# A change to a kernel

A Trainium2 kernel in Tile. Each change is traced through the code before it is run; then its result is given, and at the end why.

## The inputs

From the reference program:

~~~python
D_MODEL = 1024
BATCH = 1
SEQ = 256
DEPTH = 2
GRID_W = 64
CTX_LEN = 256
MLSTM_HEADS = 4
MLSTM_HEAD_DIM = D_MODEL // MLSTM_HEADS
D_MLSTM = MLSTM_HEADS * MLSTM_HEAD_DIM
MLSTM_CHUNK = 64
QK_CONV = 5
N_GATES = 2 * 2 * MLSTM_HEADS
FOURIER_GROUPS = 4
D_FOURIER = D_MODEL
FOURIER_GROUP_DIM = D_FOURIER // FOURIER_GROUPS
D_CONV = D_MODEL
DW_KERNEL = 31
D_FF = 2816
N_BRANCH = 3
D_BRANCH = D_MODEL
ALPHA = (2 * DEPTH) ** 0.25
BETA = (8 * DEPTH) ** -0.25
LN_EPS = 1e-5
IN_SIZES = (D_MLSTM, D_MLSTM, D_MLSTM, N_GATES, D_MLSTM, D_FOURIER, D_CONV, D_CONV, N_BRANCH * D_MODEL)
N_IN = sum(IN_SIZES)
N_QKVG = 3 * D_MLSTM + N_GATES
kernel_name = "hybrid_mlstm_fnet_conformer_prefix_dit"
_drawn_inputs = setup_inputs
def setup_inputs(seed: int = 0) -> dict:
    key = jax.random.key(seed)
    ks = jax.random.split(key, 24)
    nrm = lambda k, s: jax.random.normal(k, s, dtype=jnp.float32)
    i_bias = 0.1 * nrm(ks[10], (DEPTH, 2, 1, MLSTM_HEADS))
    f_bias = jnp.linspace(3.0, 6.0, MLSTM_HEADS, dtype=jnp.float32) + 0.1 * nrm(ks[11], (DEPTH, 2, 1, MLSTM_HEADS))
    return {
        "x": nrm(ks[0], (BATCH, SEQ, D_MODEL)),
        "c": nrm(ks[1], (BATCH, D_MODEL)),
        "ctx": nrm(ks[2], (BATCH, CTX_LEN, D_MODEL)),
        "c_ctx": nrm(ks[3], (D_MODEL,)),
        "w_ada": nrm(ks[4], (DEPTH, D_MODEL, 9 * D_MODEL)) * (0.5 * D_MODEL ** -0.5),
        "b_ada": 0.02 * nrm(ks[5], (DEPTH, 9 * D_MODEL)),
        "ln_g": 1.0 + 0.02 * nrm(ks[6], (DEPTH, 3, D_MODEL)),
        "ln_b": 0.02 * nrm(ks[7], (DEPTH, 3, D_MODEL)),
        "ffn_w1": nrm(ks[8], (DEPTH, 2, D_MODEL, D_FF)) * D_MODEL ** -0.5,
        "ffn_w3": nrm(ks[9], (DEPTH, 2, D_MODEL, D_FF)) * D_MODEL ** -0.5,
        "ffn_w2": nrm(ks[12], (DEPTH, 2, D_FF, D_MODEL)) * (D_FF ** -0.5 * BETA),
        "w_in": nrm(ks[13], (DEPTH, D_MODEL, N_IN)) * D_MODEL ** -0.5,
        "b_gates": jnp.concatenate([i_bias, f_bias], axis=2).reshape(DEPTH, N_GATES),
        "qk_conv_w": nrm(ks[14], (DEPTH, QK_CONV, 2 * D_MLSTM)) * QK_CONV ** -0.5,
        "mh_norm_g": 1.0 + 0.02 * nrm(ks[15], (DEPTH, D_MLSTM)),
        "dw_w": nrm(ks[16], (DEPTH, DW_KERNEL, D_CONV)) * DW_KERNEL ** -0.5,
        "dw_b": 0.02 * nrm(ks[17], (DEPTH, D_CONV)),
        "conv_norm_g": 1.0 + 0.02 * nrm(ks[18], (DEPTH, D_CONV)),
        "conv_norm_b": 0.02 * nrm(ks[19], (DEPTH, D_CONV)),
        "w_branch": nrm(ks[20], (DEPTH, N_BRANCH, D_BRANCH, D_MODEL)) * D_BRANCH ** -0.5,
        "w_out": nrm(ks[21], (DEPTH, D_MODEL, D_MODEL)) * (D_MODEL ** -0.5 * BETA),
    }
def setup_inputs(seed=0):
    import zlib
    import numpy as np
    out = dict(_drawn_inputs(seed))
    spreads = {}
    factors = {'ctx': 2.706,
     'c_ctx': 3.442,
     'b_ada': 5.534,
     'mh_norm_g': 49.999,
     'dw_b': 8.0,
     'conv_norm_g': 38.649,
     'conv_norm_b': 36.773}
    for name, (base, spread) in spreads.items():
        noise = np.random.default_rng([zlib.crc32(name.encode()), seed]).standard_normal(out[name].shape)
        drawn = base * np.exp(spread * noise) if base else spread * noise
        out[name] = jnp.asarray(drawn.astype(out[name].dtype))
    for name, factor in factors.items():
        out[name] = (out[name] * factor).astype(out[name].dtype)
    return out
~~~

## The kernel

This version passes the check below. Parts that the changes do not touch are left out, as marked.

~~~python
import math
from contextlib import ExitStack
import numpy as np
import concourse.bass as bass
from concourse import mybir
F32 = mybir.dt.float32
F32R = mybir.dt.float32r
AF = mybir.ActivationFunctionType
ALU = mybir.AluOpType
PSUM = bass.MemoryType.PSUM
L = 2
P = 128
D = 1024
KT = 8
TX = 256
NH = 4
DH = 256
FF = 2816
FT = 22
GROUPS = [range(0, 6), range(6, 14), range(14, 22)]
QKC = 5
DWC = 31
ALPHA = (2 * L) ** 0.25
EPS = 1e-5
GRID_W = 64
C_ADA = 0
C_LNG = 72
C_LNB = 96
C_QK = 120
C_MH = 200
C_DW = 208
C_DWB = 456
C_CNG = 464
C_CNB = 472
C_BG = 480
NPC = 481
T_Q, T_K, T_O, T_F, T_CV, T_CG, T_MG = 0, 8, 16, 24, 32, 40, 48
NST = 72
XR = slice(0, TX)
CR = slice(TX, 2 * TX)
def hybrid_kernel(tc, x, ctx, pos, cc, wada, pcol, w1, w3, w2a, w2b, wst, wv, wg, wbr, wout, dfc, dft, idn, lnrow, out):
    nc = tc.nc
    es = ExitStack()
    cst = es.enter_context(tc.tile_pool(name="cst", bufs=1))
    wp = es.enter_context(tc.tile_pool(name="wp", bufs=4))
    sp = es.enter_context(tc.tile_pool(name="sp", bufs=1))
    sm = es.enter_context(tc.tile_pool(name="sm", bufs=1))
    mmp = es.enter_context(tc.tile_pool(name="mmp", bufs=4, space=PSUM))
    atp = es.enter_context(tc.tile_pool(name="atp", bufs=4, space=PSUM))
    drp = es.enter_context(tc.tile_pool(name="drp", bufs=1, space=bass.MemoryType.DRAM))
    cnt = [0]
    def nm(s):
        cnt[0] += 1
        return f"{s}_{cnt[0]}"
    def slot(name, w=512, dt=F32):
        return sp.tile([P, 516], dt, tag="S", bufs=NS, name=nm(name))[:, :w]
    def pair(name, T):
        if T <= 256:
            t = slot(name, 512, F32R)
            return t[:, 0:T], t[:, 256:256 + T]
        return slot(name + "H", T, F32R), slot(name + "L", T, F32R)
    def aslot(name, w=512, dt=F32):
        return sp.tile([P, 516], dt, tag="A", bufs=NA, name=nm(name))[:, :w]
    def apair(name, T):
        if T <= 256:
            t = aslot(name, 512, F32R)
            return t[:, 0:T], t[:, 256:256 + T]
        return aslot(name + "H", T, F32R), aslot(name + "L", T, F32R)
    def own(name, bufs, w=512, full=512):
        return sp.tile([P, full], F32, tag=name, bufs=bufs, name=nm(name))[:, :w]
    def small(name, w, bufs=1):
        return sm.tile([P, w], F32, tag=name, bufs=bufs, name=nm(name))
    def bank(pool, name):
        return pool.tile([P, 512], F32, tag="ps", name=nm(name))
    act = nc.scalar.activation
    V = nc.vector
    PE = nc.tensor
    ident = cst.tile([P, P], F32, name="ident")
    nc.sync.dma_start(out=ident, in_=idn)
    sc = cst.tile([P, KT, 32], F32, name="sc")
    cct = cst.tile([P, KT, 2], F32, name="cct")
    nc.sync.dma_start(out=cct, in_=cc)
    pc = cst.tile([P, L, NPC], F32, name="pc")
    pw = aslot("pw", 272).rearrange("p (k c) -> p k c", k=4)
    onem = cst.tile([P, P], F32, name="onem")
    nc.gpsimd.memset(onem, 1.0 / D)
    ones = cst.tile([P, TX], F32, name="ones")
    nc.gpsimd.memset(ones, 1.0)
    mhalf = cst.tile([P, 8], F32, name="mhalf")
    nc.gpsimd.memset(mhalf, -0.5)
    nc.gpsimd.memset(sc, 0.0)
    act(sc[:, :, 0:2], cct, AF.Silu)
    pick = cst.tile([P, 2, 32], F32, name="pick")
    nc.gpsimd.memset(pick, 0.0)
    for s in range(2):
        nc.gpsimd.memset(pick[:, s, s:s + 1], 1.0)
    RT = cst.tile([P, 512], F32, name="RT")
    RM = cst.tile([P, 512], F32, name="RM")
    RMh = cst.tile([P, 512], F32R, name="RMh")
    RMl = cst.tile([P, 512], F32R, name="RMl")
    identr = cst.tile([P, P], F32R, name="identr")
    V.tensor_copy(identr, ident)
    me = cst.tile([P, 2], F32, name="me")
    nc.gpsimd.memset(RT, 0.0)
    nc.gpsimd.memset(RM, 0.0)
    nc.gpsimd.memset(me, 0.0)
    ada = [cst.tile([P, 9, 2, KT], F32, name=f"ada{l}") for l in range(L)]
    mod = [cst.tile([P, 3, 2, 2, KT], F32, name=f"mod{l}") for l in range(L)]
    lng = cst.tile([P, L, 2, 24], F32, name="lng")
    qkw = cst.tile([P, L, 80], F32, name="qkw")
    dww = cst.tile([P, L, 256], F32, name="dww")
    mhg = cst.tile([P, L, KT], F32, name="mhg")
    def col(l, c):
        return pc[:, l, c:c + 1]
    def prep_params():
        for l in range(L):
            V.tensor_scalar(lng[:, l, 0, :], pc[:, l, C_LNG:C_LNG + 24], ALPHA, None, op0=ALU.mult)
            V.tensor_scalar(lng[:, l, 1, :], pc[:, l, C_LNB:C_LNB + 24], ALPHA, None, op0=ALU.mult)
            V.tensor_copy(qkw[:, l, 0:40], pc[:, l, C_QK:C_QK + 40])
            V.tensor_scalar(qkw[:, l, 40:80], pc[:, l, C_QK + 40:C_QK + 80], DH ** -0.5, None, op0=ALU.mult)
            V.tensor_scalar(dww[:, l, 0:248], pc[:, l, C_DW:C_DW + 248], 0.5, None, op0=ALU.mult)
            V.tensor_scalar(mhg[:, l, :], pc[:, l, C_MH:C_MH + 8], 0.5, None, op0=ALU.mult)
    queue = []
    busy = [False]
    def bg(n):
        if busy[0]:
            return
        busy[0] = True
        while n > 0 and queue:
            try:
                next(queue[0])
                n -= 1
            except StopIteration:
                queue.pop(0)
        busy[0] = False
    def flush():
        while queue:
            bg(1)
    rate = [0.0]
    debt = [0.0]
    def tick():
        debt[0] += rate[0]
        n = int(debt[0])
        debt[0] -= n
        bg(n)
    def wchunk(src, w=1024):
        tick()
        with tc.high_priority(offset=PRE):
            raw = wp.tile([P, 1024], F32, tag="raw", bufs=NR, name=nm("raw"))[:, :w]
            nc.sync.dma_start(out=raw, in_=src)
            hi = wp.tile([P, 1024], F32R, tag="hi", bufs=NW, name=nm("whi"))[:, :w]
            lo = wp.tile([P, 1024], F32R, tag="lo", bufs=NW, name=nm("wlo"))[:, :w]
            act(hi, raw, AF.Copy)
            V.tensor_tensor(lo, raw, hi.bitcast(F32), op=ALU.subtract)
        return hi, lo
    def split_into(h, l, src):
        act(h, src, AF.Copy)
        V.tensor_tensor(l, src, h.bitcast(F32), op=ALU.subtract)
    def mm3(ps, W, X, ks, cs, first=True, last=True):
        n = len(ks)
        for i, kt in enumerate(ks):
            wh = W[0][:, i * P:(i + 1) * P]
            wl = W[1][:, i * P:(i + 1) * P]
            xh, xl = X[kt][0][:, cs], X[kt][1][:, cs]
            PE.matmul(ps, wh, xh, start=first and i == 0, stop=False)
            PE.matmul(ps, wh, xl, start=False, stop=False)
            PE.matmul(ps, wl, xh, start=False, stop=last and i == n - 1)
    def proj(tiles, X, nk, T, halves):
        parts = [XR, CR] if halves and T == 512 else [slice(0, T)]
        for r in parts:
            for ps, W, *x_only in tiles:
                if r == XR or not any(x_only):
                    mm3(ps[:, r], W, X, range(nk), r)
    def streams(T):
        return [(0, XR)] if T == TX else [(0, XR), (1, CR)]
    def ada_job(l, v):
        ss = range(1 if l == L - 1 and v > 4 else 2)
        for half in range(2):
            accs = [own("acc", 2) for _ in ss]
            for kt in range(0, KT, 2):
                raw = wp.tile([P, 1024], F32, tag="raw", bufs=NR, name=nm("araw"))
                nc.sync.dma_start(out=raw.rearrange("p (k c) -> p k c", k=2),
                                  in_=wada[l, kt * P:(kt + 2) * P, v * D + 512 * half:v * D + 512 * half + 512]
                                  .rearrange("(k p) c -> p k c", k=2))
                for k in range(2):
                    w = raw[:, 512 * k:512 * k + 512]
                    for s in ss:
                        c = sc[:, kt + k, s:s + 1]
                        if kt + k == 0:
                            V.tensor_scalar(accs[s], w, c, None, op0=ALU.mult)
                        else:
                            V.scalar_tensor_tensor(accs[s], w, c, accs[s], op0=ALU.mult, op1=ALU.add)
                yield
            ps = bank(atp, "adaps")
            for s in ss:
                for j in range(4):
                    PE.matmul(ps[32 * j:32 * j + 32, 0:P], pick[:, s, :], accs[s][:, j * P:(j + 1) * P],
                              start=s == 0, stop=s == ss[-1])
            rows = own("adar", 1, P, P)
            act(rows, ps[:, 0:P], AF.Copy)
            pt = bank(atp, "adat")
            PE.transpose(pt[:, 0:P], rows, ident)
            view = pt[:, 0:P].rearrange("p (j q) -> p j q", j=4)
# ... lines 204 to 208 left out
        if kind == 2 and sub != 1:
            V.tensor_scalar(ada[l][:, v, 0:len(ss), :], ada[l][:, v, 0:len(ss), :], 0.5, None, op0=ALU.mult)
        if kind == 1:
            for s in ss:
                sh, scl = ada[l][:, v - 1, s, :], ada[l][:, v, s, :]
                A, B = mod[l][:, sub, 0, s, :], mod[l][:, sub, 1, s, :]
# ... lines 215 to 223 left out
    def need(l, *vs):
        while any((l, v) not in ready_ada for v in vs):
            bg(1)
    def modcol(l, sub, which, s, dt):
        need(l, 3 * sub, 3 * sub + 1)
        return mod[l][:, sub, which, s, dt:dt + 1]
    def gatecol(l, sub, s, dt):
        need(l, 3 * sub + 2)
        return ada[l][:, 3 * sub + 2, s, dt:dt + 1]
    class Norm:
        def __init__(self):
            self.acc = {}
            self.rest = {0: [], 1: []}
        def add(self, s, y, late=False):
            if late:
                q = own("sq", 2, 256, 256)
                act(q, y, AF.Square)
                self.rest[s].append((y[:, 0:P], y[:, P:2 * P], q[:, 0:P], q[:, P:2 * P]))
                return
            if s not in self.acc:
# ... lines 244 to 251 left out
            V.tensor_tensor(a[:, 256:512], a[:, 256:512], q, op=ALU.add)
        def token_stats(self, s, pool=atp, center=None):
            ps = bank(pool, "lnps")
            for j in range(4):
# ... lines 256 to 263 left out
            rr = small("lnrr", 4, 2)
            nc.gpsimd.tensor_tensor(rr[:, 0:2], red, mhalf[:, 0:2], op=ALU.pow)
            if center:
                center(st)
# ... lines 268 to 270 left out
        def stats(self, s):
            rr = self.token_stats(s)
            pb = bank(atp, "lnb")
            for j in range(4):
                PE.matmul(pb[:, j * P:(j + 1) * P], rr[:, j:j + 1].to_broadcast([P, P]), ident, start=True, stop=True)
            bc = own("lnbc", 2)
            act(bc, pb, AF.Copy)
            return bc
    def norm_tile(bc, y):
        V.tensor_tensor(y, y, bc[:, 0:256], op=ALU.mult)
        V.tensor_tensor(y, y, bc[:, 256:512], op=ALU.add)
    def new_operand(T):
        return [pair("op", T) for _ in range(KT)]
    def modulate(src, U, dt, l, sub, s, r):
        u = own("u", 3, 256, 256)
        act(u, src, AF.Identity, scale=modcol(l, sub, 0, s, dt), bias=modcol(l, sub, 1, s, dt))
        split_into(U[dt][0][:, r], U[dt][1][:, r], u)
    def ln_close(bc, s, r, ys, nxt, U):
        for dt in range(KT):
            y = ys[dt][:, r]
            norm_tile(bc, y)
            modulate(y, U, dt, nxt[0], nxt[1], s, r)
    later = []
    def rescale(ys, l, j):
        for dt in range(KT):
            y = ys[dt]
            act(y, y, AF.Identity, scale=lng[:, l, 0, 8 * j + dt:8 * j + dt + 1],
                bias=lng[:, l, 1, 8 * j + dt:8 * j + dt + 1])
    def run_later():
        while later:
            later.pop(0)()
    class Output:
        def __init__(self):
            self.rows = []
            for n in range(4):
                t = aslot("lnrow")
                nc.sync.dma_start(out=t, in_=lnrow[:, n, :])
                self.rows.append(t)
            self.ps = [[bank(atp, "outps") for _ in range(2)] for _ in range(2)]
        def add(self, dt, y, g):
            c = dt % 4 * P
            yg = own("u", 3, 256, 256)
            act(yg, y, AF.Copy, scale=g)
            for tt in range(2):
                PE.transpose(self.ps[dt // 4][tt][:, c:c + P], yg[:, tt * P:(tt + 1) * P], ident)
        def finish(self, N):
            cent = {}
            def center(st):
                nm_ = small("nmean", 2)
                V.tensor_scalar(nm_, st[:, 0:2], -1.0, None, op0=ALU.mult)
                for hf in range(2):
                    for tt in range(2):
                        cent[hf, tt] = o = aslot("outs")
                        V.scalar_tensor_tensor(o, self.rows[hf], nm_[:, tt:tt + 1], self.ps[hf][tt],
                                               op0=ALU.mult, op1=ALU.add)
# ... lines 326 to 331 left out
    def residual(ps, ys, dt, l, sub, s, r, psr):
        V.scalar_tensor_tensor(ys[dt][:, r], ps[:, psr], gatecol(l, sub, s, dt), ys[dt][:, r],
                               op0=ALU.mult, op1=ALU.add)
    def closing(ys, l, sub, T, get_chunk, X, ks, nxt):
        N = Norm()
        O = Output() if nxt is None else None
        tail = TAIL if T == 512 else 0
        U = None
        for dt in range(KT - tail):
            ps = bank(mmp, "clo")
            mm3(ps[:, 0:T], get_chunk(dt), X, ks, slice(0, T))
            for s, r in streams(T):
                residual(ps, ys, dt, l, sub, s, r, r)
                N.add(s, ys[dt][:, r], T == TX and dt == KT - 1)
            if O and dt:
                O.add(dt - 1, ys[dt - 1], col(l, C_LNG + 8 * sub + dt - 1))
        bcs = {}
        if tail:
            W = {dt: get_chunk(dt) for dt in range(KT - tail, KT)}
            for s, r in streams(T):
                for dt in range(KT - tail, KT):
                    ps = bank(mmp, "clo")
                    mm3(ps[:, 0:256], W[dt], X, ks, r)
                    residual(ps, ys, dt, l, sub, s, r, slice(0, 256))
                    N.add(s, ys[dt][:, r], s == 0 and dt == KT - 1)
                bcs[s] = N.stats(s)
        if O:
            O.add(KT - 1, ys[KT - 1], col(l, C_LNG + 8 * sub + KT - 1))
            O.finish(N)
            return None
        U = new_operand(T)
        for s, r in streams(T):
            ln_close(bcs[s] if s in bcs else N.stats(s), s, r, ys, nxt, U)
        later.append(lambda y=ys: rescale(y, l, sub))
        return U
    def ffn(l, i, X, ys, T, nxt):
        sub = 2 * i
        G = {}
        def gated(fts, halves=False):
            tiles = []
            for ft in fts:
                for n, w in enumerate((w1, w3)):
                    W = ready[ft][n] if ft in ready else wchunk(w[l, i, ft])
                    tiles.append((bank(mmp, "ffps"), W))
                ready.pop(ft, None)
            proj(tiles, X, KT, T, halves)
            for n, ft in enumerate(fts):
                p1, p3 = tiles[2 * n][0], tiles[2 * n + 1][0]
                sg = aslot("sg", T)
                act(sg, p1[:, 0:T], AF.Silu)
                V.tensor_tensor(sg, p3[:, 0:T], sg, op=ALU.mult)
                G[ft] = pair("g", T) if T == TX else (aslot("gh", T, F32R), slot("gl", T, F32R))
                split_into(G[ft][0], G[ft][1], sg)
        gated([0, 1], not ready)
        run_later()
        for ft in range(2, 7):
            gated([ft])
        for gi, grp in enumerate(GROUPS):
            def chunk(dt):
                if gi == 0:
                    return wchunk(w2a[l, i, dt], 768)
                return wchunk(w2b[l, i, gi - 1, dt])
            if gi == 2:
                flush()
                U = closing(ys, l, sub, T, chunk, G, list(grp), nxt)
                break
            for dt in range(KT):
                ps = bank(mmp, "w2ps")
                mm3(ps[:, 0:T], chunk(dt), G, list(grp), slice(0, T))
                for s, r in streams(T):
                    residual(ps, ys, dt, l, sub, s, r, r)
            for ft in grp:
                del G[ft]
            for ft in range(grp[-1] + 2, min(grp[-1] + 10, FT)):
                gated([ft])
        return U
    def conv_taps(dst, src, wcols, n, T):
        dv = dst.rearrange("p (s t) -> p s t", t=TX)
        sv = src.rearrange("p (s t) -> p s t", t=TX)
        for j in range(n):
            o = j - n // 2
            if o == 0:
                continue
            a, b = max(0, -o), TX - max(0, o)
            V.scalar_tensor_tensor(dv[:, :, a:b], sv[:, :, a + o:b + o], wcols[:, j:j + 1], dv[:, :, a:b],
                                   op0=ALU.mult, op1=ALU.add)
            yield
    def mixer(l, X, ys, nxt):
        TQ = 512 if l == 0 else TX
        last = l == L - 1
        hs = drp.tile([KT, P, TQ], F32, name=f"hs{l}")
        cs = drp.tile([KT, P, TQ], F32, name=f"cs{l}")
        pg = bank(mmp, "gps")
        first = [(pg, wchunk(wg[l]))]
        early = {}
        for t in (T_K, T_K + 1, T_Q):
            early[t] = bank(atp, "qk")
            first.append((early[t], wchunk(wst[l, t]), t == T_Q and last))
        proj(first, X, KT, 512, True)
        (restore,) = later
        del later[:]
        for dt in range(KT):
            nc.sync.dma_start(out=hs[dt], in_=ys[dt][:, 0:TQ])
        gs = aslot("gs")
        act(gs, pg, AF.Identity, bias=col(l, C_BG))
# ... lines 437 to 440 left out
        act(lf, lf, AF.Ln, bias=ones[:, 0:1])
        V.tensor_scalar(mn, gs, 0.0, None, op0=ALU.min)
        V.tensor_tensor(lf, mn, lf, op=ALU.subtract)
        RF = aslot("RF")
        for s, r in ((1, CR), (0, XR)):
            for d in range(2):
                q = 64 * d
                def rev(ap):
                    return ap[:, ::-1] if d else ap
                V.tensor_tensor_scan(rev(RF[q:q + 4, r]), ones[q + 32:q + 36, :], rev(lf[q + 32:q + 36, r]), 0.0,
                                     op0=ALU.mult, op1=ALU.add)
                V.tensor_tensor(RT[q:q + 4, r], gs[q:q + 4, r], RF[q:q + 4, r], op=ALU.subtract)
                V.tensor_tensor_scan(rev(RM[q:q + 4, r]), rev(RT[q:q + 4, r]), rev(RT[q:q + 4, r]),
                                     0.0 if s else me[q:q + 4, 0:1], op0=ALU.max, op1=ALU.max)
                V.tensor_tensor(RT[q + 32:q + 36, r], RF[q:q + 4, r], RM[q:q + 4, r], op=ALU.add)
                if s:
                    e = r.start if d else r.stop - 1
                    V.tensor_tensor(me[q:q + 4, 0:1], RF[q:q + 4, e:e + 1], RM[q:q + 4, e:e + 1], op=ALU.add)
                    V.tensor_copy(me[q:q + 4, 1:2], RF[q:q + 4, e:e + 1])
        pt = bank(atp, "gt")
        for tt in range(4):
            PE.transpose(pt[:, tt * P:(tt + 1) * P], RT[:, tt * P:(tt + 1) * P], ident)
# ... lines 463 to 466 left out
        act(enm, pv[:, :, :, 32:36], AF.Exp, scale=-1.0)
        split_into(RMh, RMl, RM)
        E = small("E", 8)
        idv = ident.rearrange("p (d q) -> p d q", d=2)[:, :, 0:4]
        V.tensor_scalar(E.rearrange("p (d h) -> p d h", d=2), idv, me[:, 1:2], None, op0=ALU.mult)
        pe = bank(atp, "pe")
        PE.matmul(pe[:, 0:8], ones[:, 0:P], E, start=True, stop=True)
        fend = small("fend", 8)
# ... lines 475 to 478 left out
        NC = Norm()
        def conv_job(dt):
# ... lines 481 to 495 left out
            for s, r in streams(TQ):
                NC.add(s, y[:, r])
            nc.sync.dma_start(out=cs[dt], in_=y)
            yield
        for dt in range(KT):
            queue.append(conv_job(dt))
        rate[0] = (RC1 if last else RC0) / 100
        Ha = [slot("ha", TQ) for _ in range(KT)]
        Vt = {}
        def qk_tile(t, tile, T):
            if t + tile in early:
                ps = early.pop(t + tile)
            else:
                ps = bank(mmp, "qk")
                proj([(ps, wchunk(wst[l, t + tile]))], X, KT, T, False)
            o = slot("qk", T)
            w = qkw[:, l, 5 * (t + tile):5 * (t + tile) + 5]
            act(o, ps[:, 0:T], AF.Identity, scale=w[:, 2:3])
            for _ in conv_taps(o, ps[:, 0:T], w, QKC, T):
                pass
            return o
        def v_pair(hp):
            Ws = [wchunk(wv[l, hp, c]) for c in range(4)]
            for t0 in (0, 2):
                pss = [bank(mmp, "v") for _ in range(2)]
                for kt in range(KT):
                    wh, wl = (w[:, (kt % 2) * 512:(kt % 2) * 512 + 512] for w in Ws[kt // 2])
                    for ps, tt in zip(pss, (t0, t0 + 1)):
                        xh, xl = (a[:, tt * P:(tt + 1) * P] for a in X[kt])
                        PE.matmul(ps, xh, wh, start=kt == 0, stop=False)
                        PE.matmul(ps, xh, wl, start=False, stop=False)
                        PE.matmul(ps, xl, wh, start=False, stop=kt == KT - 1)
                for ps, tt in zip(pss, (t0, t0 + 1)):
                    v = slot("v", 516)
                    vv = v.rearrange("p (h e) -> p h e", h=2)
                    act(vv[:, :, 0:256], ps.rearrange("p (h e) -> p h e", h=2), AF.Copy)
                    V.tensor_scalar(vv[:, :, 256:258], vv[:, :, 0:2], 1.0, 1.0, op0=ALU.min, op1=ALU.max)
                    Vt[2 * hp, tt] = v[:, 0:257]
                    Vt[2 * hp + 1, tt] = v[:, 258:515]
        lay = [[(0, 0, 256), (256, 128, 128)], [(0, 0, 128), (128, 0, 256)]]
        def weigh(h, s, qT, kT):
            c0 = TX * s
            def scores(k0):
                ps = bank(atp, "pS")
                for st in range(2):
                    for kt in range(2):
                        PE.matmul(ps[:, st * 256:(st + 1) * 256], kT[kt][:, k0 + st * P:k0 + (st + 1) * P],
                                  qT[kt][:, c0:c0 + 256], start=kt == 0, stop=kt == 1)
                return ps
            pS = scores(c0)
            pC = scores(TX) if s == 0 else None
            Pm, Pc = [], []
            for d in range(2):
                pb = bank(atp, "pb")
                one = identr[:, 64 * d + h:64 * d + h + 1].to_broadcast([P, P])
                PE.matmul(pb[:, 0:256], one, RMh[:, c0:c0 + 256], start=True, stop=False)
                PE.matmul(pb[:, 0:256], one, RMl[:, c0:c0 + 256], start=False, stop=True)
                if s == 0:
# ... lines 554 to 557 left out
                    V.tensor_tensor(w, pC, w, op=ALU.mult)
                    Pc.append(w)
                pm = aslot("pm", 384)
                for st, (c, t, n) in enumerate(lay[d]):
                    act(pm[:, c:c + n], pb[:, t:t + n], AF.Exp, scale=-1.0, bias=acol[:, 2 * s + st, d, h:h + 1])
                    dc = c + (st * P - t)
                    sgn = -1 if d else 1
                    nc.gpsimd.affine_select(pm[:, dc:dc + P], pm[:, dc:dc + P], pattern=[[sgn, P]],
                                            compare_op=ALU.is_ge, fill=0.0, base=0, channel_multiplier=-sgn)
                    V.tensor_tensor(pm[:, c:c + n], pS[:, st * 256 + t:st * 256 + t + n], pm[:, c:c + n], op=ALU.mult)
                Pm.append(pm)
            return Pm, Pc
        def values(h, s, Pm, Pc):
            hh = aslot("hh")
            for tt in range(2):
                ho = hh[:, tt * 256:(tt + 1) * 256]
                rc = small("rc", 2, 4)
                for d in range(2):
                    pn = bank(atp, "pn")
                    terms = []
                    for st, (c, t, n) in enumerate(lay[d]):
                        if t <= tt * P < t + n:
                            cc_ = c + tt * P - t
                            terms.append((Pm[d][:, cc_:cc_ + P], Vt[h, 2 * s + st]))
                    if s == 0:
                        for st in range(2):
                            terms.append((Pc[d][:, st * 256 + tt * P:st * 256 + (tt + 1) * P], Vt[h, 2 + st]))
                    for n, (a, b) in enumerate(terms):
                        PE.matmul(pn[:, 0:257], a, b, start=n == 0, stop=n == len(terms) - 1)
                    act(rc[:, d:d + 1], pn[:, 256:257], AF.Abs)
                    V.tensor_scalar(rc[:, d:d + 1], rc[:, d:d + 1], enm[:, 2 * s + tt, d, h:h + 1], None, op0=ALU.max)
                    V.reciprocal(rc[:, d:d + 1], rc[:, d:d + 1])
                    if d == 0:
                        act(ho, pn[:, 0:256], AF.Copy, scale=rc[:, 0:1])
                    else:
                        V.scalar_tensor_tensor(ho, pn[:, 0:256], rc[:, 1:2], ho, op0=ALU.mult, op1=ALU.add)
# ... lines 594 to 597 left out
                rs = small("rs", 2, 4)
                V.tensor_scalar(rs[:, 0:1], mv[:, 1:2], EPS, None, op0=ALU.add)
                nc.gpsimd.tensor_tensor(rs[:, 1:2], rs[:, 0:1], mhalf[:, 0:1], op=ALU.pow)
                V.tensor_scalar(ho, ho, mv[:, 0:1], rs[:, 1:2], op0=ALU.subtract, op1=ALU.mult)
            return hh
        def gated_heads(h, s, hh, so):
            c0 = TX * s
            pT = bank(atp, "pT")
            for vt in range(2):
                for tt in range(2):
                    PE.transpose(pT[:, vt * 256 + tt * P:vt * 256 + tt * P + P],
                                 hh[:, tt * 256 + vt * P:tt * 256 + vt * P + P], ident)
            for vt in range(2):
                V.tensor_tensor(Ha[2 * h + vt][:, c0:c0 + 256], pT[:, vt * 256:(vt + 1) * 256],
                                so[vt][:, c0:c0 + 256], op=ALU.mult)
        gates = {}
        def gate_ahead(b, dt):
            pm_ = bank(mmp, "mg")
            proj([(pm_, wchunk(wst[l, T_MG + 8 * b + dt]))], X, KT, TQ, False)
            gates[b, dt] = th = aslot("th", TQ)
            act(th, pm_[:, 0:TQ], AF.Tanh, scale=0.5)
        done = []
        kTs = {}
        def keys(h):
            if h < NH and h not in kTs:
                kTs[h] = [qk_tile(T_K, 2 * h + i, 512) for i in range(2)]
        for h in range(NH):
# ... lines 625 to 635 left out
            for i in range(2):
                dt = 2 * h + i
                ps = bank(mmp, "o")
                proj([(ps, wchunk(wst[l, T_O + dt]))], X, KT, TQ, False)
                o = slot("so", TQ)
                act(o, ps[:, 0:TQ], AF.Tanh, scale=0.5)
                act(o, o, AF.Identity, scale=mhg[:, l, dt:dt + 1], bias=mhg[:, l, dt:dt + 1])
                so.append(o)
            for n in order:
                done.append((h, n, values(h, n, *pw_.pop(n)), so))
        for dt in range(LA0):
            gate_ahead(0, dt)
        while done:
            gated_heads(*done.pop(0))
        merged = [None] * KT
        def branch(b, H, at=None, do=None):
            for dt in range(KT):
                if dt == at:
                    do()
                if (b, dt) not in gates:
                    gate_ahead(b, dt)
                th = gates.pop((b, dt))
                pb_ = bank(mmp, "br")
                proj([(pb_, wchunk(wbr[l, b, dt]))], H, KT, TQ, False)
                if b == 0:
                    merged[dt] = slot("mrg", TQ)
                    V.scalar_tensor_tensor(merged[dt], th, 1.0, pb_[:, 0:TQ], op0=ALU.add, op1=ALU.mult)
                else:
                    V.scalar_tensor_tensor(th, th, 1.0, pb_[:, 0:TQ], op0=ALU.add, op1=ALU.mult)
                    V.tensor_tensor(merged[dt], merged[dt], th, op=ALU.add)
        def operand_of(src):
            U = []
            for dt in range(KT):
                U.append(pair("op", TQ))
                split_into(U[dt][0], U[dt][1], src[dt])
            return U
        def table(src, w):
            raw = aslot("tabr", w)
            nc.sync.dma_start(out=raw, in_=src)
            t = (aslot("tabh", w, F32R), aslot("tabl", w, F32R))
            split_into(t[0], t[1], raw)
            return t
        chan = table(dfc, 512)
        time = [table(dft[:, k, :], 516) for k in range(2)]
        branch(0, operand_of(Ha))
        del Ha
        mid = small("mid", 16)
        midr = [sm.tile([P, 16], F32R, tag=t, bufs=1, name=nm(t)) for t in ("midh", "midl")]
        Hb = [None] * KT
        def groups(g):
            fT = []
            for i in range(2):
                ps = bank(mmp, "f")
                proj([(ps, wchunk(wst[l, T_F + 2 * g + i]))], X, KT, TQ, False)
                f = apair("f", TQ)
                split_into(f[0], f[1], ps[:, 0:TQ])
                fT.append(f)
            return fT
        def over_channels(g, s, fT):
            pq = []
            ps = bank(atp, "pq")
            for tt in range(2):
                o = ps[:, tt * 256:(tt + 1) * 256]
                for ct in range(2):
                    fh, fl = (a[:, s * TX + tt * P:s * TX + (tt + 1) * P] for a in fT[ct])
                    ch, cl = (a[:, ct * 256:(ct + 1) * 256] for a in chan)
                    PE.matmul(o, fh, ch, start=ct == 0, stop=False)
                    PE.matmul(o, fh, cl, start=False, stop=False)
                    PE.matmul(o, fl, ch, start=False, stop=ct == 1)
            for tt in range(2):
                o = ps[:, tt * 256:(tt + 1) * 256]
                t = aslot("pq", 512, F32R)
                hi, lo = t[:, 0:256], t[:, 256:512]
                V.tensor_copy(mid[:, (2 * s + tt) * 4 + g:(2 * s + tt) * 4 + g + 1], o[:, P:P + 1])
                act(hi[:, 0:P], o[:, 0:P], AF.Copy)
                act(hi[:, P:256], o[:, P:256], AF.Copy, scale=-1.0)
                V.tensor_tensor(lo[:, 0:P], o[:, 0:P], hi[:, 0:P].bitcast(F32), op=ALU.subtract)
                V.scalar_tensor_tensor(lo[:, P:256], o[:, P:256], -1.0, hi[:, P:256].bitcast(F32),
                                       op0=ALU.mult, op1=ALU.subtract)
                z = t.bitcast(F32).rearrange("p (a b) -> p a b", a=2)[:, :, P:P + 1]
                nc.gpsimd.memset(z, 0.0)
                pq.append((hi, lo))
            return pq
        def over_time(g, s, r, pq):
            ps = bank(atp, "hb")[:, 0:TX + 2]
            n = 0
            for tt in range(2):
                for part in range(2):
                    ph, pl = (a[:, part * P:(part + 1) * P] for a in pq[tt])
                    ch, cl = (a[:, part * 258:(part + 1) * 258] for a in time[tt])
                    PE.matmul(ps, ph, ch, start=n == 0, stop=False)
                    PE.matmul(ps, ph, cl, start=False, stop=False)
                    PE.matmul(ps, pl, ch, start=False, stop=n == 3)
                    n += 1
            fwd, bwd = ps[:, 0:TX], ps[:, 1:TX + 1][:, ::-1]
            split_into(Hb[g][0][:, r], Hb[g][1][:, r], fwd)
            split_into(Hb[4 + g][0][:, r], Hb[4 + g][1][:, r], bwd)
        fT = [groups(0)]
        for g in range(4):
            Hb[g] = pair("op", TQ)
            Hb[4 + g] = pair("op", TQ)
            pqs = [over_channels(g, s, fT[g]) for s, r in streams(TQ)]
            if g < 3:
                fT.append(groups(g + 1))
            for s, r in streams(TQ):
                over_time(g, s, r, pqs[s])
        n = 8 * len(streams(TQ))
        split_into(midr[0][:, 0:n], midr[1][:, 0:n], mid[:, 0:n])
        ps = bank(atp, "mid")[0:4]
        for s, r in streams(TQ):
            for tt in range(2):
                mh, ml = (m[:, (2 * s + tt) * 4:(2 * s + tt) * 4 + 4] for m in midr)
                ch, cl = (a[:, 0:TX] for a in time[tt])
                PE.matmul(ps[:, r], mh, ch, start=tt == 0, stop=False)
                PE.matmul(ps[:, r], mh, cl, start=False, stop=False)
                PE.matmul(ps[:, r], ml, ch, start=False, stop=tt == 1)
        rows = [a[0:4] for a in apair("mid", TQ)]
        split_into(rows[0], rows[1], ps[:, 0:TQ])
        for g in range(4):
            for part in range(2):
                nc.sync.dma_start(out=Hb[4 + g][part][0:1, :].bitcast(F32),
                                  in_=rows[part][g:g + 1, :].bitcast(F32))
        Hc = []
        def conv_norm():
# ... lines 760 to 762 left out
            for dt in range(KT):
                y = aslot("cn", TQ)
                nc.sync.dma_start(out=y, in_=cs[dt])
                for s, r in streams(TQ):
                    norm_tile(bcs[s], y[:, r])
                act(y, y, AF.Silu, scale=col(l, C_CNG + dt), bias=col(l, C_CNB + dt))
                hc = pair("op", TQ)
                split_into(hc[0], hc[1], y)
                Hc.append(hc)
        branch(1, Hb, CNAT, conv_norm)
        del Hb
        for dt in range(LA2):
            gate_ahead(2, dt)
        branch(2, Hc)
        del Hc
        M = []
        ys = []
        for dt in range(KT):
            m = pair("op", TQ)
            act(m[0], merged[dt], AF.Copy, scale=0.5)
            V.scalar_tensor_tensor(m[1], merged[dt], 0.5, m[0].bitcast(F32), op0=ALU.mult, op1=ALU.subtract)
            M.append(m)
            merged[dt] = None
            y = slot("y", TQ)
            nc.sync.dma_start(out=y, in_=hs[dt])
            ys.append(y)
        restore(ys)
        U = closing(ys, l, 1, TQ, lambda dt: wchunk(wout[l, dt]), M, range(KT), nxt)
        return U, ys
    U = new_operand(512)
    ys = [slot("y") for _ in range(KT)]
    ready = {}
    for part in range(4):
        ps = bank(atp, "adaps")
        dts = range(2 * part, 2 * part + 2)
        k2 = slice(2 * part, 2 * part + 2)
        for kt in range(0, KT, 2):
            raw = wp.tile([P, 1024], F32, tag="raw", bufs=NR, name=nm("araw"))
            for k in range(2):
                nc.sync.dma_start(out=raw[:, 512 * k:512 * k + 512].rearrange("p (v c) -> p v c", v=2),
                                  in_=wada[0, (kt + k) * P:(kt + k + 1) * P, 0:2 * D]
                                  .rearrange("k (v c) -> k v c", v=2)[:, :, 256 * part:256 * part + 256])
            for k in range(2):
                for j in range(4):
                    PE.matmul(ps[32 * j:32 * j + 32, 0:P], sc[:, kt + k, :],
                              raw[:, 512 * k + P * j:512 * k + P * j + P],
                              start=kt + k == 0, stop=kt + k == KT - 1)
            if part == 0 and kt == 0:
                nc.sync.dma_start(out=pw, in_=pos)
                nc.sync.dma_start(out=pc, in_=pcol)
            if kt % 4 == 2:
                dt = 2 * part + kt // 4
                nc.sync.dma_start(out=ys[dt][:, XR], in_=x[:, dt, :])
                nc.sync.dma_start(out=ys[dt][:, CR], in_=ctx[:, dt, :])
                yv = ys[dt][:, XR].rearrange("p (r c) -> p r c", c=GRID_W)
                pv = pw[:, dt, 0:4].unsqueeze(2) if dt < 4 else pw[:, dt - 4, 4:4 + GRID_W].unsqueeze(1)
                V.tensor_tensor(yv, yv, pv.to_broadcast([P, 4, GRID_W]), op=ALU.add)
        rows = own("adar", 1, P, P)
        act(rows, ps[:, 0:P], AF.Copy)
        pt = bank(atp, "adat")
        PE.transpose(pt[:, 0:P], rows, ident)
        view = pt[:, 0:P].rearrange("p (v hf q) -> p v hf q", v=2, hf=2)
        for v in range(2):
            bias = pc[:, 0, C_ADA + 8 * v + 2 * part:C_ADA + 8 * v + 2 * part + 2]
            for s in range(2):
                V.tensor_tensor(ada[0][:, v, s, k2], view[:, v, :, s], bias, op=ALU.add)
        for s in range(2):
            V.tensor_scalar(mod[0][:, 0, 0, s, k2], ada[0][:, 1, s, k2], 1.0, None, op0=ALU.add)
            V.tensor_copy(mod[0][:, 0, 1, s, k2], ada[0][:, 0, s, k2])
        for dt in dts:
            for s, r in streams(512):
                modulate(ys[dt][:, r], U, dt, 0, 0, s, r)
        ready.setdefault(part // 2, []).append(wchunk((w1, w3)[part % 2][0, 0, part // 2]))
    for dt in range(KT):
        act(ys[dt], ys[dt], AF.Copy, scale=ALPHA)
    prep_params()
    jobs = [(0, v) for v in range(2, 9)] + [(1, v) for v in range(9)]
    def background(n, r):
        queue.extend(ada_job(*j) for j in jobs[:n])
        del jobs[:n]
        rate[0] = r / 100
    background(J0, RA0)
    U = ffn(0, 0, U, ys, 512, (0, 1))
    rate[0] = 0.0
    U, ys = mixer(0, U, ys, (0, 2))
    background(J1, RA1)
    U = ffn(0, 1, U, ys, 512, (1, 0))
    background(len(jobs), RA2)
    U = ffn(1, 0, U, ys, 512, (1, 1))
    rate[0] = 0.0
    U, ys = mixer(1, U, ys, (1, 2))
    ffn(1, 1, U, ys, TX, None)
    es.close()
NS = 40
NA = 14
NR = 4
NW = 5
PRE = 140
TAIL = 4
J0 = 7
J1 = 4
RA0 = 135
RA1 = 75
RA2 = 75
RC0 = 240
RC1 = 255
LA0 = 2
LA2 = 2
CNAT = 6
def _tiles(w, cols):
    *lead, K, M = w.shape
    n = len(lead)
    a = w.reshape(*lead, K // P, P, M // cols, cols)
    a = a.transpose(*range(n), n + 2, n + 1, n, n + 3)
    return np.ascontiguousarray(a).reshape(*lead, M // cols, P, K // P * cols)
def _cols(a):
    *lead, K = a.shape
    a = a.reshape(*lead, K // P, P)
    return np.moveaxis(a, -1, 0)
def _sincos(rows, cols, d):
    quarter = d // 4
    f = np.float32
    omega = f(1.0) / (f(10000.0) ** (np.arange(quarter, dtype=f) / f(quarter)))
    r = np.arange(rows, dtype=f)[:, None] * omega
    c = np.arange(cols, dtype=f)[:, None] * omega
    re = np.concatenate([np.sin(r), np.cos(r)], axis=-1)
    ce = np.concatenate([np.sin(c), np.cos(c)], axis=-1)
    return np.concatenate([re.T.reshape(4, P, rows), ce.T.reshape(4, P, cols)], axis=2).transpose(1, 0, 2).astype(f)
def _feature_major(a):
    return np.ascontiguousarray(a.T.reshape(KT, P, -1).transpose(1, 0, 2))
def layout(i):
# ... lines 894 to 896 left out
    a["ctx"] = _feature_major(i["ctx"][0])
    a["pos"] = _sincos(TX // GRID_W, GRID_W, D)
    a["cc"] = np.ascontiguousarray(np.stack([_cols(i["c"][0]), _cols(i["c_ctx"])], axis=-1))
    a["wada"] = np.ascontiguousarray(i["w_ada"])
# ... lines 901 to 932 left out
    a["wout"] = _tiles(i["w_out"], P)
    n = np.arange(TX)
    ang = 2 * math.pi * ((n[:, None] * n[None, :]) % TX) / TX
    cos, sin = (f(ang).astype(np.float32) / np.float32(16) for f in (np.cos, np.sin))
    a["dfc"] = np.concatenate([cos[:, 0:P + 1], sin[:, 1:P]], axis=1).reshape(2, P, 256).transpose(1, 0, 2).reshape(P, 512)
    tab = np.concatenate([cos, cos[:, 0:2], sin, sin[:, 0:2]], axis=1)
    a["dft"] = tab.reshape(2, P, 516).transpose(1, 0, 2)
    rows = np.stack([i["ln_g"][L - 1, 2], i["ln_b"][L - 1, 2]]).reshape(1, 4, 512)
    a["lnrow"] = np.broadcast_to(rows, (P, 4, 512))
    a["idn"] = np.eye(P, dtype=np.float32)
    return {k: np.ascontiguousarray(v) for k, v in a.items()}
NAMES = ["x", "ctx", "pos", "cc", "wada", "pcol", "w1", "w3", "w2a", "w2b", "wst", "wv", "wg", "wbr", "wout", "dfc",
         "dft", "idn", "lnrow"]
def kernel(**inputs):
    import concourse.bacc as bacc
# ... lines 948 to 952 left out
    for k in NAMES:
        v = arrays[f"in_{k}_dram"]
        aps.append(nc.dram_tensor(f"in_{k}_dram", v.shape, mybir.dt.from_np(v.dtype), kind="ExternalInput").ap())
    o = nc.dram_tensor("out_0_dram", (TX, D), F32, kind="ExternalOutput").ap()
    with TileContext(nc) as tc:
        hybrid_kernel(tc, *aps, o)
    r = run_bass_kernel_spmd(nc, [arrays], core_ids=[0])
    return r.results[0]["out_0_dram"].reshape(1, TX, D)
~~~

## The check

Each version is built for the chip and then run in the instruction-level simulator with its race detector on. The run must end, and the outputs must be finite and agree with the reference within bounds. A version can fail by a data race, a semaphore race, a deadlock, NaN or inf, wrong values, a read of memory that it has not written, or a refusal by the build. The simulator fills memory that was never written with NaN and refuses most reads of bytes that still belong to an earlier tile. Tile gives a tile its slot at its first write; tiles of one tag take their slots in the order in which the code first writes them, while other ready work may be reordered; a deadlock over slots is found when the kernel is built.

## Change 1, to the kernel above

~~~diff
--- before.py
+++ after.py
@@ -53,14 +53,16 @@
         cnt[0] += 1
         return f"{s}_{cnt[0]}"
     def slot(name, w=512, dt=F32):
-        return sp.tile([P, 516], dt, tag="S", bufs=NS, name=nm(name))[:, :w]
+        return sp.tile([P, 512], dt, tag="S", bufs=NS, name=nm(name))[:, :w]
+    def vslot(name, w=512, dt=F32):
+        return sp.tile([P, 516], dt, tag="V", bufs=8, name=nm(name))[:, :w]
     def pair(name, T):
         if T <= 256:
             t = slot(name, 512, F32R)
             return t[:, 0:T], t[:, 256:256 + T]
         return slot(name + "H", T, F32R), slot(name + "L", T, F32R)
     def aslot(name, w=512, dt=F32):
-        return sp.tile([P, 516], dt, tag="A", bufs=NA, name=nm(name))[:, :w]
+        return sp.tile([P, 512], dt, tag="A", bufs=NA, name=nm(name))[:, :w]
     def apair(name, T):
         if T <= 256:
             t = aslot(name, 512, F32R)
@@ -75,6 +77,8 @@
     act = nc.scalar.activation
     V = nc.vector
     PE = nc.tensor
+    pad = sp.tile([P, 48], F32, tag="pad", bufs=1, name="pad")
+    nc.gpsimd.memset(pad[0:1, 0:1], 0.0)
     ident = cst.tile([P, P], F32, name="ident")
     nc.sync.dma_start(out=ident, in_=idn)
     sc = cst.tile([P, KT, 32], F32, name="sc")
@@ -526,7 +530,7 @@
                         PE.matmul(ps, xh, wl, start=False, stop=False)
                         PE.matmul(ps, xl, wh, start=False, stop=kt == KT - 1)
                 for ps, tt in zip(pss, (t0, t0 + 1)):
-                    v = slot("v", 516)
+                    v = vslot("v", 516)
                     vv = v.rearrange("p (h e) -> p h e", h=2)
                     act(vv[:, :, 0:256], ps.rearrange("p (h e) -> p h e", h=2), AF.Copy)
                     V.tensor_scalar(vv[:, :, 256:258], vv[:, :, 0:2], 1.0, 1.0, op0=ALU.min, op1=ALU.max)
@@ -658,7 +662,7 @@
                 pb_ = bank(mmp, "br")
                 proj([(pb_, wchunk(wbr[l, b, dt]))], H, KT, TQ, False)
                 if b == 0:
-                    merged[dt] = slot("mrg", TQ)
+                    merged[dt] = vslot("mrg", TQ)
                     V.scalar_tensor_tensor(merged[dt], th, 1.0, pb_[:, 0:TQ], op0=ALU.add, op1=ALU.mult)
                 else:
                     V.scalar_tensor_tensor(th, th, 1.0, pb_[:, 0:TQ], op0=ALU.add, op1=ALU.mult)
@@ -669,14 +673,15 @@
                 U.append(pair("op", TQ))
                 split_into(U[dt][0], U[dt][1], src[dt])
             return U
-        def table(src, w):
+        def table(src, w, how):
             raw = aslot("tabr", w)
-            nc.sync.dma_start(out=raw, in_=src)
+            nc.sync.dma_start(out=raw.rearrange(how, c=256), in_=src)
             t = (aslot("tabh", w, F32R), aslot("tabl", w, F32R))
             split_into(t[0], t[1], raw)
             return t
-        chan = table(dfc, 512)
-        time = [table(dft[:, k, :], 516) for k in range(2)]
+        chan = table(dfc, 512, "p (a c) -> p (a c)")
+        time = [table(dft[:, k, :].rearrange("p (a c) -> p a c", c=258)[:, :, 0:256], 512, "p (a c) -> p a c")
+                for k in range(2)]
         branch(0, operand_of(Ha))
         del Ha
         mid = small("mid", 16)
@@ -717,19 +722,22 @@
                 pq.append((hi, lo))
             return pq
         def over_time(g, s, r, pq):
-            ps = bank(atp, "hb")[:, 0:TX + 2]
+            ps = bank(atp, "hb")[:, 0:TX]
             n = 0
             for tt in range(2):
                 for part in range(2):
                     ph, pl = (a[:, part * P:(part + 1) * P] for a in pq[tt])
-                    ch, cl = (a[:, part * 258:(part + 1) * 258] for a in time[tt])
+                    ch, cl = (a[:, part * TX:(part + 1) * TX] for a in time[tt])
                     PE.matmul(ps, ph, ch, start=n == 0, stop=False)
                     PE.matmul(ps, ph, cl, start=False, stop=False)
                     PE.matmul(ps, pl, ch, start=False, stop=n == 3)
                     n += 1
-            fwd, bwd = ps[:, 0:TX], ps[:, 1:TX + 1][:, ::-1]
-            split_into(Hb[g][0][:, r], Hb[g][1][:, r], fwd)
-            split_into(Hb[4 + g][0][:, r], Hb[4 + g][1][:, r], bwd)
+            split_into(Hb[g][0][:, r], Hb[g][1][:, r], ps)
+            a, b = r.start, r.start + 1
+            back = ps[:, 1:TX][:, ::-1]
+            split_into(Hb[4 + g][0][:, b:r.stop], Hb[4 + g][1][:, b:r.stop], back)
+            act(Hb[4 + g][0][:, a:b], ps[:, 0:1], AF.Copy)
+            V.tensor_tensor(Hb[4 + g][1][:, a:b], ps[:, 0:1], Hb[4 + g][0][:, a:b].bitcast(F32), op=ALU.subtract)
         fT = [groups(0)]
         for g in range(4):
             Hb[g] = pair("op", TQ)
@@ -783,14 +791,14 @@
             V.scalar_tensor_tensor(m[1], merged[dt], 0.5, m[0].bitcast(F32), op0=ALU.mult, op1=ALU.subtract)
             M.append(m)
             merged[dt] = None
-            y = slot("y", TQ)
+            y = vslot("y", TQ)
             nc.sync.dma_start(out=y, in_=hs[dt])
             ys.append(y)
         restore(ys)
         U = closing(ys, l, 1, TQ, lambda dt: wchunk(wout[l, dt]), M, range(KT), nxt)
         return U, ys
     U = new_operand(512)
-    ys = [slot("y") for _ in range(KT)]
+    ys = [vslot("y") for _ in range(KT)]
     ready = {}
     for part in range(4):
         ps = bank(atp, "adaps")
@@ -853,7 +861,7 @@
     U, ys = mixer(1, U, ys, (1, 2))
     ffn(1, 1, U, ys, TX, None)
     es.close()
-NS = 40
+NS = 32
 NA = 14
 NR = 4
 NW = 5
~~~

### Trace

1. The diff, hunk by hunk.
 - `slot` and `aslot` tiles shrink from 516 to 512 columns. A new `vslot` has tag "V", 8 buffers and 516 columns.
 - A `pad` tile of 48 columns is added, with a one-element memset.
 - `v` tiles in `v_pair` move to tag V.
 - `merged[dt]` moves to tag V.
 - `table` takes a rearrange string. `time` drops the two wrap columns per half, so it goes from 516 to 512 wide.
 - `over_time` uses 256 PSUM columns, and the reversed copy is split into columns 1..255 plus column 0.
 - The reloaded `y` in `mixer` and the first `ys` move to tag V.
 - `NS` goes from 40 to 32.

2. SBUF space. Before: (40 + 14) x 2080 = 112320 bytes per partition, since Tile pads each slot of 2064 bytes to a multiple of 32. After: 46 x 2048 + 8 x 2080 = 110848, plus 192 for `pad`, which is 111040. The total falls by 1280 bytes, so space closes. `pad` is never read and its write covers `[0:1, 0:1]`.

3. Tag V, order of first writes: 8 `ys`, 8 `v`, 8 `mrg`, 8 `y`, and again 8 `v`, 8 `mrg`, 8 `y` in layer 1. Could `v` wait on a `ys` that is needed later? After `proj(first, ...)`, `nc.sync.dma_start(out=hs[dt], in_=ys[dt][:, 0:TQ])` is the last read of the old `ys`, because `restore(ys)` is called with the new list. The first `v` comes after it. `v_pair` makes 2 x 4 = 8 tiles, and their readers are the `values` calls, all before `branch(0, ...)`. `merged[0]` therefore gets a slot. At the end, `m[1]` is the last reader of `merged[dt]`, and `y` for the same dt is written after it, so one slot returns for each one taken. Tag V closes.

4. The tables. `dft[:, k, :].rearrange("p (a c) -> p a c", c=258)[:, :, 0:256]` takes cos 0..255 from columns 0..255 and sin 0..255 from 258..513, since `tab` is cos, two wrap columns, sin, two wrap columns. `raw.rearrange("p (a c) -> p a c", c=256)` is [128, 2, 256], the same shape as the source. For `chan`, "p (a c) -> p (a c)" leaves 512 columns. `part * TX` then selects cos at 0 and sin at 256, and `mid` still reads `a[:, 0:TX]`, the cosines. All of `raw` is written by the DMA before `split_into` reads it.

5. The reversed copy. Before, output column 0 was `ps[256]`, the repeat of frequency 0, and column j was `ps[256-j]`. Now `ps[:, 1:TX][:, ::-1]` gives 255 columns 255..1, placed at `b:r.stop`, and `ps[:, 0:1]` goes to `a:b`. For r = CR, a = 256, b = 257, and 257..511 is also 255 columns. Both halves of column 0 are written (ACT for hi, DVE for lo), so every byte is written before `branch(1, Hb, ...)`. The operands are PSUM in, SBUF out, on ScalarE and VectorE, both of which may read PSUM. Row 0 is overwritten later by the `rows` DMA onto `Hb[4 + g][part][0:1, :]`, a tracked dependency on the same tile. The values agree with the old ones.

6. Tag S with 32 buffers, ffn at T = 512. `pair` returns two separate slots at 512 columns, so U takes 16. `gl` peaks at tiles 6..14, which is 9. That makes 25. In `closing`, the new operand's 16 slots come after the last `gated`, when the old U has been read for the last time, beside 8 `gl`. That is 24, and fits.

7. Tag S in mixer 0, heads. X holds 16 slots, Ha at most 8, and q, k and `so` tiles share the rest. Lines 625-635 are left out, so the exact head peak cannot be formed. `conv_job` is partly left out too and could only add to the count.

8. Tag S in mixer 0, `operand_of(Ha)`. TQ is 512 here, so `U.append(pair("op", TQ))` takes two S slots per dt, while `split_into(U[dt][0], U[dt][1], src[dt])` frees one `Ha[dt]` afterwards. Question: does the last trip fit beside X? X is 16 slots. It is still read by `gate_ahead`, through `proj([(pm_, ...)], X, ...)`, and by `groups`, through `T_F + 2 * g + i`.
 - Before dt = 0: 16 + 8 = 24 live, 8 free. H0 and L0 take two; Ha[0] returns one. Free: 7.
 - Before dt = 3: 16 + 5 + 6 = 27 live, 5 free. After it: 4.
 - Before dt = 7: 16 (X) + 1 (Ha[7]) + 14 (U[0..6]) = 31 live, 1 free.
 - At dt = 7: `act(h, src, AF.Copy)` takes the last slot for H7. `V.tensor_tensor(l, src, ...)` needs a slot for L7 while reading Ha[7] itself. That is a 33rd slot out of 32.

9. Can any of the 32 be freed before L7's first write?
 - Ha[7] cannot, since the subtraction that writes L7 is one of its readers.
 - U[0..7] cannot, since `branch(0, ...)` runs `mm3` over all `range(8)`, the last step of which reads L7's pair, each output tile keeps its `mmp` bank (4 buffers) past that step, and U[0..6] are read by all eight output tiles.
 - X cannot. Its readers include the gates of `branch(2, Hc)`. Those `th` tiles lie in tag A with 14 buffers, first written in code order, and a `th` of branch 0 is released only after `pb_`, whose matmuls need L7. 24 `th` tiles cannot all be written first, so X keeps readers that depend on branch 0.
 - The tag V slots are a different pool and do not help.
 The wait therefore closes on itself: L7 waits for a slot, and every holder waits on L7.

10. Against the old constant: with 40 buffers the `v` tiles are already dead at this point, so the peak there was 33, and after that X 16 + operand 16 + merged 8 = 40, which fitted exactly. Moving `merged` out leaves 32 in the steady state of branch 0, but not the 33 of the hand-over. This explains the chosen 32 and the missing slot.

11. Layer 1: TQ = 256, `pair` takes one slot per dt, X is 16, and Ha and U replace each other one for one. The peak is 16 + 1 + 8 = 25, so only layer 0 is affected.

12. Weighing: the tables, the reversed copy, tag V and the space all close. The slot count in `operand_of(Ha)` of layer 0 needs 33 of 32 on every schedule, as the first writes of tag S follow code order. The forecast is a deadlock over slots, found while the kernel is built, before any value is computed.

Verdict before the run: it deadlocks (chance of passing: 4 in 100).

### Result

The version deadlocked.

~~~text
DeadlockException: Deadlock detected!
Tile opL_1037_6277 (needed by I-6279, InstTensorTensor from kernel.py::162) is waiting for a slot of tag 'S' of pool 'sp' (bufs=32); all of that tag's slots are held by ha_632_3929, opH_1022_6248, opH_1024_6252, opH_1026_6256, opH_1028_6260, opH_1030_6264, opH_1032_6268, opH_1034_6272, opH_1036_6276, opH_566_3530, opH_568_3532, opH_570_3534, opH_572_3536, opH_574_3538, opH_576_3540, opH_578_3542, opH_580_3544, opL_1023_6249, opL_1025_6253, opL_1027_6257, opL_1029_6261, opL_1031_6265, opL_1033_6269, opL_1035_6273, opL_567_3531, opL_569_3533, opL_571_3535, opL_573_3537, opL_575_3539, opL_577_354 [cut]
Tile whi_1077_6550 (needed by I-6552, InstActivation from kernel.py::157) is waiting for a slot of tag 'hi' of pool 'wp' (bufs=5); all of that tag's slots are held by whi_1040_6289, whi_1045_6326, whi_1055_6402, whi_1067_6485, whi_1073_6519.
Tile raw_1096_6696 (needed by I-6697, InstDMACopy from kernel.py::154) is waiting for a slot of tag 'raw' of pool 'wp' (bufs=4); all of that tag's slots are held by raw_1076_6548, raw_1079_6578, raw_1086_6620, raw_1091_6659.
Tile cv_1071_6516 (needed by I-6523, InstMatmult from kernel.py::169) is waiting for a slot of tag 'ps' of pool 'mmp' (bufs=4); all of that tag's slots are held by br_1038_6280, br_1043_6319, br_1053_6395, br_1063_6469.
If the tiles on a line above must be live at the same time, raise bufs= for their tag or give some of them another tag.
  line 965, in kernel: with TileContext(nc) as tc:
~~~

## Trying a fix

Steps 8 and 9 found this: opL_1037 is L7 of operand_of(Ha), needed by the line-162 subtraction that still reads ha_632, with all 32 slots of tag S held. The 'hi', 'raw' and 'ps' lines follow from it; the holder list is cut. A repair must supply a 33rd place without growing SBUF.

~~~diff
--- before.py
+++ after.py
@@ -671,5 +671,8 @@
             U = []
             for dt in range(KT):
-                U.append(pair("op", TQ))
+                if TQ > TX and dt == KT - 1:
+                    U.append((slot("opH", TQ, F32R), vslot("opL", TQ, F32R)))
+                else:
+                    U.append(pair("op", TQ))
                 split_into(U[dt][0], U[dt][1], src[dt])
             return U
~~~

Tag S now peaks at 16 + 15 + 1 = 32. L7 takes a dead v slot of tag V; merged[0] to merged[6] take the other seven. merged[7] waits for L7, whose last matmul comes before merged[7]'s own write, so no cycle. Space is unchanged. Later, X 16 plus Hb or Hc 16 fills tag S exactly, as 40 less merged did before. The risk is a fault in left-out lines; it weighs little. Chance of passing: 91 in 100.

The patched version passed the check.

The patched version was built without a deadlock and passed in the simulator, so the closed slot wait is gone; it was not run on a chip. The patch cures the fault and adds no wait that `merged[7]` did not already have through `pb_`. It gives up only tag V's separation from operand tiles. "must supply a 33rd place without growing SBUF" overstates: no printed line shows that one slot more would not fit. The code shows no second place to mend.

## Why change 1 failed

The rule is Tile's: a tile holds its slot until its last access, read or write, is done, and first writes within a tag follow code order. A pair whose second write still reads its source therefore needs both slots before the source's slot returns. Before the change, `NS = 40` protected `operand_of(Ha)`: the eight slots meant for `merged` were in the same tag and not yet written at this hand-over.

On a chip. The build stops while the instructions are being ordered, so no program exists and nothing reaches a chip.

The trace in hindsight. The forecast was right, and step 8 decided it. Recounted, the space sum of step 2 (111040 bytes), the 25 and 24 of step 6, the 40 of step 10 and the 25 of step 11 hold. One sentence of step 9 is false: tag V is another tag of the same pool `sp`, as `vslot` shows, and not a different pool. Its conclusion stands for the failing version, because slots are shared only within a tag; the patched version gets round that by writing one low half under tag V. Step 7 rested on left-out lines and did not carry the verdict. The deadlock alone said nothing of the tables or the reversed copy; the patched version keeps both and passed with them.

To carry over. When a change lowers the buffer count of a tag to its steady-state sum, count the hand-over too: where each step takes two slots and returns one only after its second write, the peak is one above what the last step leaves live.
